# A change to a kernel

A Trainium2 kernel in raw Bass. Each change is traced through the code before it is run; then its result is given, and at the end why.

## The inputs

From the reference program:

~~~python
D_MODEL = 1024
BATCH = 1
SEQ = 512
DEPTH = 2
CTX_LEN = 256
GRID_W = 64
Q_BLOCK = 128
ROPE_THETA = 10000.0
EPS = 1e-6
F_GROUPS = 4
F_GROUP_DIM = 128
F_WIDTH = F_GROUPS * F_GROUP_DIM
MLA_HEADS = 8
MLA_Q_RANK = 256
MLA_KV_RANK = 256
MLA_NOPE_DIM = 64
MLA_ROPE_DIM = 32
MLA_QK_DIM = MLA_NOPE_DIM + MLA_ROPE_DIM
MLA_V_DIM = 64
MLA_WIDTH = MLA_HEADS * MLA_V_DIM
GQA_HEADS = 8
GQA_KV_HEADS = 2
GQA_GROUP = GQA_HEADS // GQA_KV_HEADS
GQA_HEAD_DIM = 64
GQA_WIDTH = GQA_HEADS * GQA_HEAD_DIM
GQA_KV_WIDTH = GQA_KV_HEADS * GQA_HEAD_DIM
N_BRANCHES = 3
D_FF = 4 * D_MODEL
N_MOD = 6
KV_COLS = MLA_KV_RANK + MLA_ROPE_DIM + 2 * GQA_KV_WIDTH
KV_SPLITS = (MLA_KV_RANK, MLA_KV_RANK + MLA_ROPE_DIM, MLA_KV_RANK + MLA_ROPE_DIM + GQA_KV_WIDTH)
REST_SPLITS = (F_WIDTH, F_WIDTH + MLA_Q_RANK, F_WIDTH + MLA_Q_RANK + GQA_WIDTH)
IN_COLS = KV_COLS + F_WIDTH + MLA_Q_RANK + GQA_WIDTH + N_BRANCHES * D_MODEL
HEAD_DIM = 64
N_A_LAYERS = DEPTH // 2
MEM_HEADS = 4
def setup_inputs(seed=0):
    out = dict(first_inputs(seed))
    for name, value in second_inputs(seed + 1).items():
        if name != "x":
            out[name + "_2"] = value
    return out
def setup_inputs(seed=0):
    import zlib
    import numpy as np
    out = dict(_drawn_inputs(seed))
    spreads = {}
    factors = {'ctx': 7.273,
     'b_ada': 4.072,
     'b_gate': 8.0,
     'mla_q_g': 8.0,
     'mla_kv_g': 8.0,
     'w_uq': 6.29,
     'w_uk': 6.879,
     'gqa_q_g': 8.0,
     'gqa_k_g': 8.0,
     'a_norm_2': 3.991,
     'a_q_norm_2': 8.0,
     'a_k_norm_2': 7.757,
     'a_lambda_q1_2': 3.689,
     'a_subln_2': 7.095,
     'kv_norm_2': 8.0,
     'b_norm_2': 8.0,
     'mem_norm_2': 8.0,
     'mem_q_norm_2': 8.0,
     'mem_k_norm_2': 8.0}
    for name, (base, spread) in spreads.items():
        noise = np.random.default_rng([zlib.crc32(name.encode()), seed]).standard_normal(out[name].shape)
        drawn = base * np.exp(spread * noise) if base else spread * noise
        out[name] = __import__('jax').numpy.asarray(drawn.astype(out[name].dtype))
    for name, factor in factors.items():
        out[name] = (out[name] * factor).astype(out[name].dtype)
    return out
~~~

## The kernel

This version passes the check below. Parts that the changes do not touch are left out, as marked.

~~~python
from collections import namedtuple
from contextlib import ExitStack, contextmanager
import itertools
from math import sqrt
import numpy as np
import concourse.bass as bass
from concourse import mybir
F32 = mybir.dt.float32
F32R = mybir.dt.float32r
I32 = mybir.dt.int32
ALU = mybir.AluOpType
ACT = mybir.ActivationFunctionType
AX_X = mybir.AxisListType.X
ds = bass.ds
P = 128
D = 1024
KD = D // P
S, M = 512, 256
T = S + M
XT, CT, NT = S // P, M // P, T // P
DEPTH = 2
EPS = 1e-6
H = 8
NOPE, ROT, QK = 64, 32, 96
HD = 64
KVH = 2
KV_COLS = 256 + ROT + 2 * KVH * HD
F_COL = KV_COLS
CQ_COL = F_COL + 512
QG_COL = CQ_COL + 256
GATE_COL = QG_COL + 512
REST = GATE_COL - KV_COLS
KR_COL, KG_COL, VG_COL = 256, 256 + ROT, 256 + ROT + KVH * HD
# ... lines 34 to 52 left out
        self.sem, self.n = sem, 0
class Chain:
    def __init__(self, sem):
        self.sem, self.base, self.k = sem, 0, 0
    def link(self, eng, ins):
        self.k += 1
        ins.then_inc(self.sem, 1)
        eng.wait_ge(self.sem, self.base + self.k)
# ... lines 61 to 73 left out
def bc(ap, axis, n):
    v = ap.unsqueeze(axis)
    shape = list(v.shape)
    shape[axis] = n
    return v.to_broadcast(shape)
def build(nc, A, out):
    ctx = ExitStack()
    with ctx:
        def sb(name, *shape, dt=F32):
            return ctx.enter_context(nc.sbuf_tensor(name, [P, *shape], dt))
        places = {}
# ... lines 85 to 89 left out
        def signal(name):
            return Signal(ctx.enter_context(nc.semaphore(name)))
        @contextmanager
        def block(join=True):
            yield Lanes(nc)
            if join:
                nc.all_engine_barrier()
        X = placed("X", NT, D)
        HT = placed("HT", KD, T)
        ring = [placed(f"ring{s}", SLOT) for s in range(SLOTS)]
        U = placed("U", 34128)
        ident = sb("ident", P)
        rope = sb("rope", XT, 96)
# ... lines 103 to 105 left out
        grow = sb("grow", 2, HD)
# ... lines 107 to 109 left out
        def view(at, *shape):
            n = int(np.prod(shape))
            v = U[:, at:at + n]
            if len(shape) == 2:
                return v.rearrange("p (a b) -> p a b", b=shape[1])
            if len(shape) == 3:
                return v.rearrange("p (a b c) -> p a b c", b=shape[1], c=shape[2])
            return v
        P1 = view(0, NT, GATE_COL)
        O = view(0, NT, D)
# ... lines 120 to 126 stand in the diff
        at_att = at_ft + 8 * T
        ATT = 30144 - at_att
        GB_ROWS = view(at_ft, 2, D)
        G_ROWS = view(at_ft + 2 * D, 2, D)
        at_xn = at_ft + 4 * D
        XN = view(at_xn, D)
        XN_SPARE = view(at_ft, D)
        ps = ctx.enter_context(nc.psum_tensor("ps", [P, 8, 512], F32))
# ... lines 135 to 140 left out
        mm_done = signal("mm_done")
        evac_done = signal("evac_done")
        act_done = signal("act_done")
        dve_done = signal("dve_done")
# ... lines 145 to 147 left out
        xn_ready = signal("xn_ready")
# ... lines 149 to 159 left out
        dft_loaded = signal("dft_loaded")
# ... lines 161 to 179 left out
        x_stored = signal("x_stored")
# ... lines 181 to 196 left out
        j_split = signal("j_split")
        v_rounded = signal("v_rounded")
        v_split = signal("v_split")
        o_taken = signal("o_taken")
# ... lines 201 to 206 stand in the diff
        p_cast = signal("p_cast")
        mac_loaded = [signal(f"mac_loaded{i}") for i in range(2)]
        mac_freed = signal("mac_freed")
        mac_summed = signal("mac_summed")
# ... lines 211 to 217 left out
        dve_chain = Chain(ctx.enter_context(nc.semaphore("dve_chain")))
# ... lines 219 to 224 left out
        def slot(s, k, n, at=0):
            return ring[s][:, at:at + k * n].rearrange("p (k n) -> p k n", n=n)
        def columns(w, k, width, base=0):
# ... lines 228 to 232 left out
        def split_operand(src, hi, lo, n):
            with block() as b:
                @b.scalar
                def _(act):
                    for k in range(KD):
                        act.activation(hi[:, k, 0:n], src[:, k, 0:n], ACT.Copy).then_inc(act_done.sem, 1)
                @b.vector
                def _(dve):
                    for k in range(KD):
                        dve.wait_ge(act_done.sem, act_done.n + k + 1)
                        last = dve.tensor_tensor(lo[:, k, 0:n], src[:, k, 0:n], hi[:, k, 0:n].bitcast(F32), ALU.subtract)
                    dve_chain.link(dve, last)
# ... lines 245 to 257 left out
        def gemm(G, mms, evac, depth, split=None, join=True, ready=None, loads=None, macs=None, behind=None, between=None, pieced=None, given=False, beside=None, middle=None):
            n, parts, issue = streams[at_stream[0]]
            at_stream[0] += 1
            with block(join) as b:
# ... lines 262 to 310 left out
                if split:
                    name, cols, hi, pieces, *more = split
                    scale = more[0] if more else (None, None)
# ... lines 314 to 377 left out
                    sp.dma_start(rope[:, :, :], A["rope"].rearrange("(t p) c -> p t c", p=P)).then_inc(loaded.sem, 16)
                @b.scalar
                def _(act):
                    cc = stat[:, 0:16].rearrange("p (k c) -> p k c", c=2)
                    with nc.allow_non_contiguous_dma("columns of the conditionings"):
                        act.dma_start(cc[:, :, 0:1], A["c"].rearrange("a (k p) -> p k a", p=P)).then_inc(c_loaded.sem, 16)
                        act.dma_start(cc[:, :, 1:2], A["c_ctx"].rearrange("(k p a) -> p k a", p=P, a=1)).then_inc(c_loaded.sem, 16)
                    act.wait_ge(c_loaded.sem, 32)
                    act.activation(stat[:, 16:32], stat[:, 0:16], ACT.Silu).then_inc(sil_ready.sem, 1)
                @b.gpsimd
                def _(pool):
                    for sg in credited:
                        pool.sem_inc(sg.sem, CREDIT)
                @b.vector
                def _(dve):
                    dve.memset(cst[:, 0:1], EPS)
                    dve.memset(cst[:, 1:2], 1.0)
                    for i in range(2):
                        for j in range(2):
                            dve.memset(pick[:, i, j:j + 1], 1.0 if i == j else 0.0)
# ... lines 398 to 403 left out
                def _(pe):
                    pe.wait_ge(bias_loaded.sem, 48)
                    for l in range(DEPTH):
                        last = pe.transpose(ps[:, 7, l * 6 * KD:(l + 1) * 6 * KD], BIAS[0:6 * KD, l, :],
                                            ident[0:6 * KD, 0:6 * KD])
                    last.then_inc(bias_turned.sem, 1)
                @b.vector
                def _(dve):
                    dve.wait_ge(bias_turned.sem, 1)
                    turned = ps[:, 7, 0:DEPTH * 6 * KD].rearrange("p (l j) -> p l j", l=DEPTH)
                    for c in range(2):
                        for part in range(6):
                            js = slice(part * KD, (part + 1) * KD)
                            last = dve.tensor_scalar(modc[:, :, js, c], turned[:, :, js], float(part % 3 == 1), None, ALU.add)
                    dve_chain.link(dve, last)
# ... lines 419 to 439 left out
                def _(dve):
                    dve.wait_ge(mod_turned.sem, 1)
                    m = modc[:, 0, 0:2 * KD, :]
                    dve.tensor_tensor(m, m, ps[:, 7, 0:4 * KD].rearrange("p (a b) -> p a b", b=2),
                                      ALU.add).then_inc(mod_ready.sem, 1)
# ... lines 445 to 566 left out
        ROOT = stat[:, 240:336]
        def inverse_root(dve, v, n):
            r, half = ROOT[:, 0:n], stat[:, 336:336 + n]
            dve_chain.link(dve, dve.reciprocal(r, r))
            dve_chain.link(dve, dve.tensor_tensor(half, r, r, ALU.mult))
            dve_chain.link(dve, dve.tensor_tensor(half, half, v, ALU.mult))
            dve_chain.link(dve, dve.tensor_scalar(half, half, -0.5, 1.5, ALU.mult, ALU.add))
            dve_chain.link(dve, dve.tensor_tensor(v, r, half, ALU.mult))
# ... lines 575 to 607 left out
        def turn_tile(pe, p, n, xn, bank, warm=0):
# ... lines 609 to 628 left out
        def place_in_halves(act, p, l, part, t, bank):
# ... lines 630 to 632 left out
            for half in range(2):
                ks = range(half * KD // 2, (half + 1) * KD // 2)
                for k in ks:
                    last = act.activation(HT[:, k, tokens], ps[:, bank + k // 4, k % 4 * P:(k % 4 + 1) * P], ACT.Identity,
                                          scale=modc[:, l, (part + 1) * KD + k, who:who + 1],
# ... lines 638 to 657 left out
        def gain_tile(act, p, n, t, bank):
            tokens = slice(t * P, (t + 1) * P)
            act.wait_ge(turn_done.sem, p.turned + n + 1)
            for k in range(KD):
                last = act.activation(HT[:, k, tokens], ps[:, bank + k // 4, k % 4 * P:(k % 4 + 1) * P], ACT.Identity,
                                      scale=gains[:, int(t >= XT), k:k + 1])
# ... lines 664 to 676 left out
        def first_ht():
            p = tile_pass(NT, NT)
            ada_biases()
            with block(False) as b:
# ... lines 681 to 691 left out
                def _(act):
# ... lines 693 to 696 left out
                    for t in range(NT):
# ... lines 698 to 700 left out
                        if t == 4:
                            act.wait_ge(ring_full[0].sem, 16)
                            for q in range(4):
                                act.activation(PROJECT_W[0][:, first_piece(q)], ring[0][:, first_piece(q)],
                                               ACT.Copy).then_inc(w_rounded[0].sem, 1)
                    copied(3)
                @b.gpsimd
                def _(pool):
                    for q in range(4):
                        pool.wait_ge(w_rounded[0].sem, q + 1)
                        pool.tensor_tensor(LO[0][:, first_piece(q)], ring[0][:, first_piece(q)],
                                           PROJECT_W[0][:, first_piece(q)].bitcast(F32), ALU.subtract).then_inc(w_split[0].sem, 1)
# ... lines 713 to 716 left out
                def _(sp):
                    store_hi(sp, p)
                @b.scalar
                def _(act):
                    act.wait_ge(mod_ready.sem, 1)
                    for t in range(NT):
                        place_tile(act, p, 0, 0, t, 2 * (t % 2), HALF)
                        act.wait_ge(half_placed.sem, t + 1)
                        round_tile(act, p, t)
                @b.gpsimd
                def _(pool):
                    for t in range(NT):
                        rest_tile(pool, p, t)
# ... lines 730 to 741 left out
        def half_beside(p):
            def halves(dve, u):
                if u == 0:
                    for t in range(NT):
                        place_half(dve, p, t)
# ... lines 747 to 753 stand in the diff
                                                                           *weight_parts(s, PROJECT_W, width, k, 0, width))])]
            def evac(b, n):
                @b.scalar
                def _(act):
                    def body(i):
# ... lines 759 to 857 stand in the diff
            dve_chain.link(dve, dve.tensor_reduce(sums, v, AX_X, ALU.add))
            dve_chain.link(dve, dve.tensor_scalar(sums, sums, 1.0 / width, EPS, ALU.mult, ALU.add))
        def turn(dve, src, first, second, cos, sin, tmps, done=None):
            a, c, d, e = tmps
            dve.tensor_tensor(a, first, cos, ALU.mult)
# ... lines 863 to 871 left out
        def tmp4(*shape, places=None):
            n = int(np.prod(shape))
            out = []
            for i in range(4):
# ... lines 876 to 880 left out
                out.append(v)
            return out
        def grouped(nt, nq):
            return (P1[:, 0:nt, KG_COL:VG_COL].rearrange("p t (h d) -> p t h d", d=HD),
# ... lines 885 to 908 stand in the diff
            places = [spare[:, at:at + S] for at in (0, S, 4 * T, 4 * T + S)]
            dve.tensor_tensor(kg, kg, bc(kg_sums, 3, HD), ALU.mult)
            dve_chain.link(dve, dve.tensor_tensor(qg, qg, bc(qg_sums, 3, HD), ALU.mult))
            for n, heads, src, g in ((nt, KVH, kg, 1), (nq, H, qg, 0)):
                gains = bc(bc(grow[:, g, :], 1, heads), 1, n)
                dve_chain.link(dve, dve.tensor_tensor(src, src, gains, ALU.mult))
            for heads, src in ((KVH, kg), (H, qg)):
                for t in range(0, XT, 2):
                    two = src[:, t:t + 2]
# ... lines 918 to 920 left out
        def latents(nt, nq):
            jobs = []
            for j in (2, 3, 0, 1):
                n, col = (nt, j * P) if j < 2 else (nq, CQ_COL + (j - 2) * P)
                jobs.append(([P1[:, t, col:col + P] for t in range(n)], j, n * P))
            with block(False) as b:
                @b.tensor
                def _(pe):
                    for n, (srcs, _, _) in enumerate(jobs):
                        pe.wait_ge(latents_scaled.sem, latents_scaled.n + 1 + n // 2)
                        pe.wait_ge(evac_done.sem, evac_done.n + n - 3)
                        for i, src in enumerate(srcs):
                            last = pe.transpose(ps[:, LATENT_BANKS[n] + i // 4, (i % 4) * P:(i % 4 + 1) * P], src, ident[:, :])
                        last.then_inc(mm_done.sem, 1)
                @b.scalar
                def _(act):
                    for n, (_, j, cols) in enumerate(jobs):
                        act.wait_ge(mm_done.sem, mm_done.n + n + 1)
                        src = ps[:, LATENT_BANKS[n]:LATENT_BANKS[n] + 2, :].rearrange("p a b -> p (a b)")[:, 0:cols]
                        act.activation(CTT[:, j, 0:cols], src, ACT.Identity,
                                       scale=gcol[:, j:j + 1]).then_inc(evac_done.sem, 1)
# ... lines 942 to 949 left out
        def up(nt, nq, sums_done):
# ... lines 951 to 953 left out
            groups = []
# ... lines 955 to 961 left out
            with block(False) as b:
                @b.tensor
                def _(pe):
# ... lines 965 to 967 left out
                    for g, (pairs, cols, _, _) in enumerate(groups):
# ... lines 969 to 971 left out
                        last.then_inc(mm_done.sem, 1)
                @b.scalar
                def _(act):
                    for g, (pairs, cols, dst, gain) in enumerate(groups):
                        act.wait_ge(mm_done.sem, mm_done.n + g + 1)
                        if g == 2 * nq:
                            act.wait_ge(kr_turned.sem, kr_turned.n)
# ... lines 979 to 981 left out
                        (act.activation(dst, src, ACT.Copy) if gain is None else
                         act.activation(dst, src, ACT.Copy, scale=gain)).then_inc(evac_done.sem, 1)
                @b.sync
                def _(sp):
                    sp.wait_ge(mm_done.sem, mm_done.n + len(groups))
                    for d in streams[at_stream[0]][2](sp, 0, 0):
                        d.then_inc(ring_full[0].sem, 16)
                @b.vector
                def _(dve):
                    dve.wait_ge(mm_done.sem, sums_done)
# ... lines 992 to 1000 left out
                    for t in range(0, XT, 2):
                        dve.wait_ge(evac_done.sem, evac_done.n + 2 * t + 4)
                        two = qm[:, t:t + 2]
                        turn(dve, two, two[:, :, :, 64:80], two[:, :, :, 80:96], bc(rope[:, t:t + 2, 0:16], 2, H),
                             bc(rope[:, t:t + 2, 16:32], 2, H),
                             [view(at_pr + i * 256, 2, H, 16) for i in range(4)], q_turned if t == XT - 2 else None)
                @b.gpsimd
# ... lines 1008 to 1013 stand in the diff
            ones_ready.n += 1
            q_turned.n += 1
            for s in range(2):
                ring_full[s].n += 16 * parts
            mm_done.n += len(groups)
            evac_done.n += len(groups)
        HB = 3
        PART = KD * 96
        homes = [("X", 0), ("X", 4 * T), ("U", at_ft + 4 * T)]
        QH, QL, KH, KL = [[rounded_view(f"{name}{i}", where, at + n * T, T) for i, (where, at) in enumerate(homes)]
# ... lines 1024 to 1031 left out
        NM = view(at_pr + 3072, 2, NT)
# ... lines 1033 to 1044 left out
        def attend(l, nq):
# ... lines 1046 to 1055 left out
            row = lambda h: QH[h % HB][QK:QK + 1] if mla(h) else QL[h % HB][HD:HD + 1]
# ... lines 1057 to 1092 left out
            def early(*kinds):
# ... lines 1094 to 1404 left out
        def gated(l, nq, macs):
            halves = [(0, 512), (512, T)] if nq == NT else [(0, 512)]
            G, N, H2 = 3 * len(halves), KD, 2 * KD
# ... lines 1408 to 1432 left out
            def mms(s, g, d, u):
# ... lines 1434 to 1452 left out
            def evac(b, n):
                @b.scalar
                def _(act):
# ... lines 1456 to 1468 left out
                    for u in range(n):
                        for g, (br, (c0, c1)) in enumerate(order(u)):
                            act.wait_ge(mm_done.sem, mm_done.n + u * G + g + 1)
                            act.wait_ge(evac_done.sem, evac_done.n + u * G + g)
                            act.activation(SIG[c0 // 512][:, 0:c1 - c0], ps[:, 2 * (g % 3), 0:c1 - c0], ACT.Sigmoid,
                                           bias=bgate[:, 0, ds(u + br * KD, 1)]).then_inc(act_done.sem, 1)
# ... lines 1475 to 1492 left out
                def _(dve):
                    for j in range(KD):
                        dve.wait_ge(ot_rounded.sem, ot_rounded.n + j + 1)
                        dve.tensor_tensor(OT_LO[:, j, 0:nq * P], OT[:, j, 0:nq * P], OT_HI[:, j, 0:nq * P].bitcast(F32),
                                          ALU.subtract).then_inc(ot_split.sem, 1)
                    for u in range(n):
                        begun = set()
                        for g, (br, (c0, c1)) in enumerate(order(u)):
                            dve.wait_ge(act_done.sem, act_done.n + u * G + g + 1)
                            gate, y = SIG[c0 // 512][:, 0:c1 - c0], ps[:, 2 * (g % 3) + 1, 0:c1 - c0]
                            mix = MIX[:, u, c0:c1]
                            if c0 in begun:
                                dve_chain.link(dve, dve.tensor_tensor(gate, gate, y, ALU.mult))
                                dve.wait_ge(evac_done.sem, evac_done.n + u * G + g)
                                dve.tensor_tensor(mix, mix, gate, ALU.add).then_inc(evac_done.sem, 1)
# ... lines 1508 to 1510 left out
                            if g == 1:
                                macs.take(dve, u - 1)
                                macs.pieces(dve, u, 0, 2)
                            if g == 2:
                                macs.pieces(dve, u, 2, 4)
# ... lines 1516 to 1521 stand in the diff
                free(0)
                sp.dma_start(slot(0, KD, 512), rows(A["w_o"][l])[:, :, 0:512]).then_inc(ring_full[0].sem, 16)
                def residual():
                    sp.wait_ge(mm_done.sem, mm_done.n + N * G - len(halves))
                    x_again(sp, l)
                free(1, residual)
                sp.wait_ge(mac_stored.sem, 16 * (macs.row_base + 2))
                for who in range(2 - l):
                    sp.dma_start(G_ROWS[:, who, :], mod_d[l, who, 2 * D:3 * D].partition_broadcast(P)).then_inc(g_loaded.sem, 16)
# ... lines 1531 to 1559 left out
        def mix_norm(l, nq, G, macs):
            order = [(0, 0), (1, 0), (0, 1), (1, 1)] + [(t, h) for t in range(2, nq) for h in range(2)]
            turned_after = {(2, 1): 0, (3, 0): 1} if l else {(t, 0): t - 2 for t in range(2, nq)}
            place = {th: i for i, th in enumerate(order)}
# ... lines 1564 to 1569 left out
            with block(False) as b:
# ... lines 1571 to 1628 left out
                def _(act):
                    act.wait_ge(mixed.sem, mixed_now)
                    def first_weights():
                        act.wait_ge(ring_full[1].sem, ring_full[1].n + 16)
                        for q in range(W_PIECES // 2):
                            two = slice(q * 2 * WN // W_PIECES, (q + 1) * 2 * WN // W_PIECES)
# ... lines 1635 to 1685 left out
        CH = 4
        CHUNKS = DFF // (CH * P)
        WN = KD * CH * P
        W_PIECES = 8
# ... lines 1690 to 1699 left out
        def w2_chunk(sp, l, s, c, halves=1):
# ... lines 1701 to 1705 left out
        def mlp(l, nq, mix, wo_done_at):
# ... lines 1707 to 1709 left out
            G, Z = CH * nh, 2 * nq
# ... lines 1711 to 1768 left out
                    def _(sp):
                        sp.dma_start(x_d, X[:, 0:XT, :]).then_inc(x_stored.sem, 16)
# ... lines 1771 to 2017 left out
        MK = [X[:, XT:NT, 0:512], view(18432, CT, 512)]
# ... lines 2019 to 2101 left out
        def project2(tiles, width, src, dst, w_hi=None, join=True, ready=None, bank=0, behind=None, beside=None,
                     gain=None, by=("vector", "vector"), between=None, given=False):
# ... lines 2104 to 2128 left out
        def features(tiles, src, dst, func, w_hi, by="vector", beside=None, hi=None, lo=None, scale=1.0, join=True, gain=None,
                     ready=None, behind=None, bank=0, between=None, middle=None, loads=None):
# ... lines 2131 to 2147 left out
                    def _(pool):
                        for g in range(2 * tiles):
                            pool.wait_ge(evac_done.sem, evac_done.n + g + 1)
                            pool.tensor_tensor(lo[:, g, :], dst[:, g, :], hi[g][:, :].bitcast(F32), ALU.subtract)
# ... lines 2152 to 2171 left out
            def squares(self, dve, which):
                for i in which:
                    src, v = self.groups[i][0], self.sums[i]
                    for t in range(0, src.shape[1], 2):
                        two, sq = src[:, t:t + 2], self.spare(0, src[:, t:t + 2].shape[1:])
                        dve_chain.link(dve, dve.tensor_tensor(sq, two, two, ALU.mult))
                        dve_chain.link(dve, dve.tensor_reduce(v[:, t:t + 2], sq, AX_X, ALU.add))
# ... lines 2179 to 2265 left out
                    def _(act):
                        self.round(act, 1)
# ... lines 2268 to 2303 left out
            def turn(self, pe, t):
                turn_tile(pe, self.p, t, self.source(t), self.bank(t))
# ... lines 2306 to 2620 left out
            def ends(c):
                return c if jobs[c].mem else c + 1
# ... lines 2623 to 2627 left out
            def sums_at(c):
                return base[c + 1] if pairs else (5, 5, 7, 8)[c]
# ... lines 2630 to 3178 left out
            def behind(dve, slot_index):
                if slot_index == 0:
                    dve.wait_ge(evac_done.sem, made)
                    norms.squares(dve, range(2))
                    norms.means(dve)
                    norms.normed(dve)
                    norms.gained(dve)
                    dve.sem_inc(heads_normed.sem, 1)
# ... lines 3187 to 3197 left out
        def values_and_entry(entry):
# ... lines 3199 to 3205 left out
            def behind(dve, slot_index):
                if slot_index == 1:
                    entry.norm(dve, XT + 1)
            def beside(act, slot_index, g):
# ... lines 3210 to 3239 left out
                def _(act):
                    entry.place(act, XT + 1)
                @b.gpsimd
                def _(pool):
                    for t in range(XT, NT):
                        entry.rest(pool, t)
        def memory_and_queries(split_b, entry):
            def mms(s, g, d):
# ... lines 3248 to 3256 left out
            def evac(b, n):
                @b.scalar
                def _(act):
                    for s in range(2):
                        for g in range(4):
                            act.wait_ge(mm_done.sem, mm_done.n + s * 4 + g + 1)
                            dst = QM2[:, g, :] if s else MK[1][:, g % 2, g // 2 * 256:g // 2 * 256 + 256]
                            act.activation(dst, ps[:, g, 0:256], ACT.Copy).then_inc(evac_done.sem, 1)
            def ready(pe, g):
# ... lines 3266 to 3273 left out
        def gates_ahead(tiles, src, dst, w_hi, between, middle, beside, loads):
            with block(False) as b:
                @b.scalar
                def _(act):
                    act.wait_ge(ring_full[0].sem, ring_full[0].n + 16)
                    for q in range(4):
                        piece = slice(q * tiles * 2 * P, (q + 1) * tiles * 2 * P)
                        act.activation(w_hi[0][:, piece], ring[0][:, piece], ACT.Copy).then_inc(w_rounded[0].sem, 1)
# ... lines 3282 to 3303 left out
        now = first_ht()
        for l in range(DEPTH):
            last = l == DEPTH - 1
            nq = XT if last else NT
            def ready(pe, g):
                if l:
                    last_turn(pe, g, 2, XN)
                elif g + 2 < NT:
                    pe.wait_ge(half_placed.sem, g + 1)
                    turn_tile(pe, now, g + 2, XNS[:, g + 2, :], 2 * (g % 2))
                pe.wait_ge(ht_ready.sem, now.ht + g + 1)
            early = Macs([(1, part, half) for part in (0, 1) for half in range(2)], 2, 0, 1) if l == 0 else None
# ... lines 3316 to 3323 stand in the diff
            up(NT, nq, sums_done)
            attend(l, nq)
            macs = Macs([(l, part, half) for part in (2, 3, 4, 5) for half in range(2)], 1 if last else 2, 7)
            G = gated(l, nq, macs)
            mix, wo_done_at = mix_norm(l, nq, G, macs)
            now = mlp(l, nq, mix, wo_done_at)
        second_block()
def constants():
    def angles(d_rot):
        n = d_rot // 4
        freqs = (10000.0 ** (-np.arange(n, dtype=np.float32) / n)).astype(np.float32)
        r = np.repeat(np.arange(S // 64), 64).astype(np.float32)
        c = np.tile(np.arange(64), S // 64).astype(np.float32)
# ... lines 3337 to 3343 stand in the diff
    never = np.full((P, P), -2.0 ** 100)
    causal = np.concatenate([np.eye(P), np.where(k > q, never, 0), never, np.where(k < q, never, 0)], 1)
    sticks = np.concatenate([np.eye(P), np.where(k > q, 0, never), np.where(q >= k, -1, 0), np.full((P, P), -1)], 1)
    frequencies = (500000.0 ** (-np.arange(0, R2, 2, dtype=np.float32) / R2)).astype(np.float32)
    return {
        "sticks": sticks.astype(np.float32),
        "causal": causal.astype(np.float32),
# ... lines 3351 to 3357 stand in the diff
    import concourse.bacc as bacc
    from concourse.bass_utils import run_bass_kernel_spmd as run
    nc = bacc.Bacc("TRN2", target_bir_lowering=False, num_devices=1, dynamic_dma_scratch_size=1024)
    arrays, aps = {}, {}
# ... lines 3362 to 3369 left out
~~~

## The check

Each version is built for the chip and then run in the instruction-level simulator with its race detector on. The run must end, and the outputs must be finite and agree with the reference within bounds. A version can fail by a data race, a semaphore race, a deadlock, NaN or inf, wrong values, a read of memory that it has not written, or a refusal by the build. The simulator fills memory that was never written with NaN and refuses most reads of bytes that still belong to an earlier tile.

## Change 1, to the kernel above

~~~diff
--- before.py
+++ after.py
@@ -120,7 +120,11 @@
         MIX = view(0, KD, T)
         at_ot = NT * GATE_COL
         OT = view(at_ot, KD, T)
-        DFT = X[:, 0:XT, :].rearrange("p t (a n) -> p (t a) n", n=S)
+        spectrum = X[:, :, :].rearrange("p t d -> p (t d)")
+        DFT = spectrum[:, 0:2 * S].rearrange("p (e a n) -> p e a n", e=2, a=2)
+        DFT_C = spectrum[:, 2 * S:2 * S + M].rearrange("p (e n) -> p e n", e=2)
+        FOLD = spectrum[:, 2 * D:4 * D].rearrange("p (e a d) -> p e a d", e=2, a=2)
+        FOLD_C = spectrum[:, 4 * D:5 * D].rearrange("p (e d) -> p e d", e=2)
         at_ft = at_ot + KD * T
         FT = view(at_ft, 4, T)
         CTT = view(at_ft + 4 * T, 4, T)
@@ -201,6 +205,8 @@
         ones_ready = signal("ones_ready")
         q_turned = signal("q_turned")
         latents_scaled = signal("latents_scaled")
+        folded = signal("folded")
+        ft_ready = signal("ft_ready")
         kr_turned = signal("kr_turned")
         r_ready = signal("r_ready")
         w1_free = signal("w1_free")
@@ -747,7 +753,8 @@
             return halves
         HT_HI = rounded_view("ht_hi", "U", at_ot, KD, T)
         PROJECT_W = [rounded_view(f"project_w_hi{s}", "U", at_xn + D + s * KD * 320, KD * 320) for s in range(SLOTS)]
-        def project(nt, width, col, dst, join=True, ready=None, macs=None, given=False, beside=None, more=False):
+        def project(nt, width, col, dst, join=True, ready=None, macs=None, given=False, beside=None, more=False, behind=None,
+                    rooted=None):
             def mms(s, g, d):
                 tokens = slice(g * P, (g + 1) * P)
                 return [(4 + d, width, [p for k in range(KD) for p in parts(HT_HI[:, k, tokens], HT_LO[:, k, tokens],
@@ -759,99 +766,140 @@
                         for s in range(2):
                             for g in range(nt):
                                 d = s * nt + g
+                                if rooted:
+                                    rooted(act, i * 2 + s, g)
                                 act.wait_ge(mm_done.sem, i * (2 * nt) + mm_done.n + d + 1)
                                 act.activation(dst[:, g, ds(i * (2 * width) + col + s * width, width)],
                                                ps[:, 4 + d % 4, 0:width], ACT.Copy).then_inc(evac_done.sem, 1)
                     loop(n, body)
-            gemm(nt, mms, evac, 4, (("vector", "vector"), KD * width, PROJECT_W, 4), join, ready, None, macs, given=given, beside=beside)
+            gemm(nt, mms, evac, 4, (("vector", "vector"), KD * width, PROJECT_W, 4), join, ready, None, macs, behind, given=given, beside=beside)
             if macs and not more:
                 macs.pe(nc.tensor, 3)
                 macs.take(nc.vector, 3)
                 macs.all_taken(nc.tensor)
-        AB = [view(at_ft + 4 * T + 2 * P + i * 2 * S, 2, S) for i in range(2)]
+        AB = view(at_ft + 4 * T + 2 * P, 4, S)
+        AB_C = view(28864, 4, M)
+        PQ = [view(27840 + i * S, S) for i in range(2)]
         TRIG = view(at_ft + 4 * T, 2, P)
-        def fourier_loads(now):
+        def fourier_loads(now, nq):
             sp = nc.sync
             sp.wait_ge(xn_ready.sem, now.xn + NT)
             sp.wait_ge(x_stored.sem, x_stored.n)
-            sp.dma_start(DFT, A["dft_tokens"].rearrange("(t p) n -> p t n", p=P)).then_inc(dft_loaded.sem, 16)
+            sp.dma_start(spectrum[:, 0:2 * S + M], A["dft_tokens"]).then_inc(dft_loaded.sem, 16)
             sp.dma_start(TRIG[:, :, :], A["dft_features"].rearrange("(t p) n -> p t n", p=P)).then_inc(dft_loaded.sem, 16)
             dft_loaded.n += 32
+            halves_made = evac_done.n + 2 * nq
+            with block(False) as b:
+                @b.gpsimd
+                def _(pool):
+                    pool.wait_ge(xn_ready.sem, now.xn + NT)
+                    pool.wait_ge(x_stored.sem, x_stored.n)
+                    pool.wait_ge(evac_done.sem, halves_made)
+                    f = P1[:, :, F_COL:F_COL + 512]
+                    for e, op in enumerate((ALU.add, ALU.subtract)):
+                        pool.tensor_tensor(FOLD[:, e], f[:, 0:2], f[:, 2:4], op).then_inc(folded.sem, 1)
+                    if nq > XT:
+                        for e, op in enumerate((ALU.add, ALU.subtract)):
+                            pool.tensor_tensor(FOLD_C[:, e], f[:, 4], f[:, 5], op).then_inc(folded.sem, 1)
+            folded.n += 2 + 2 * (nq > XT)
         def fourier(nt):
-            groups = [(0, XT, S, 1, f) for f in range(4)] + [(XT, CT, M, S // M, f) for f in range(4) if nt > XT]
+            groups = [(0, f) for f in range(4)] + [(1, f) for f in range(4) if nt > XT]
             N = len(groups)
-            root_first = N == XT
-            def sums_at(i, trig):
-                return 2 * i + trig + 1 + max(0, i - 1)
-            def transform_at(i):
-                return 2 * min(i + 2, N) + i + 1
+            steps = [("sums", 0)]
+            for i in range(N):
+                steps += [("sums", i + 1)] if i + 1 < N else []
+                steps += [("transform", i)]
+            steps += [("ends", N)]
+            at = {step: n + 1 for n, step in enumerate(steps)}
+            ft_0 = ft_ready.n
+            def spectrum_of(c, f):
+                return AB_C[:, f, :] if c else AB[:, f, :]
             with block(False) as b:
                 @b.tensor
                 def _(pe):
                     def sums(i):
-                        t0, n, toks, step, f = groups[i]
+                        c, f = groups[i]
+                        n = (M if c else S) // 2
+                        feats = slice(f * P, (f + 1) * P)
+                        if i >= 4:
+                            pe.wait_ge(evac_done.sem, evac_done.n + at["sums", i - 4])
+                        for e in range(2):
+                            for a in range(1 if c else 2):
+                                last = pe.matmul(ps[:, i % 4, e * n:(e + 1) * n],
+                                                 FOLD_C[:, e, feats] if c else FOLD[:, e, a, feats],
+                                                 DFT_C[:, e, :] if c else DFT[:, e, a, :],
+                                                 start=(a == 0), stop=(a == (0 if c else 1)))
+                        last.then_inc(mm_done.sem, 1)
+                    def transform(i):
+                        c, f = groups[i]
+                        n = (M if c else S) // 2
+                        pe.wait_ge(evac_done.sem, evac_done.n + at["sums", i])
+                        if i >= 2:
+                            pe.wait_ge(evac_done.sem, evac_done.n + at["transform", i - 2])
+                        x = spectrum_of(c, f).rearrange("p (e n) -> p e n", e=2)
                         for trig in range(2):
-                            if i >= 2:
-                                pe.wait_ge(evac_done.sem, evac_done.n + sums_at(i - 2, trig))
-                            for k in range(n):
-                                last = pe.matmul(ps[:, 2 * (i % 2) + trig, 0:toks // 2 + 1],
-                                                 P1[:, t0 + k, F_COL + f * P:F_COL + (f + 1) * P],
-                                                 DFT[:, trig * XT + k, 0:S // 2 + 1:step],
-                                                 start=(k == 0), stop=(k == n - 1))
-                            last.then_inc(mm_done.sem, 1)
-                    def transform(i):
-                        toks = groups[i][2]
-                        pe.wait_ge(evac_done.sem, evac_done.n + sums_at(i, 1))
-                        for trig in range(2):
-                            last = pe.matmul(ps[:, 4 + i % 2, 0:toks], TRIG[:, trig, :], AB[i % 2][:, trig, 0:toks],
-                                             start=(trig == 0), stop=(trig == 1))
+                            last = pe.matmul(ps[:, 4 + i % 2, trig * n:(trig + 1) * n], TRIG[:, trig, :],
+                                             x[:, :, trig * n // 2:(trig + 1) * n // 2], start=True, stop=True)
+                        last.then_inc(mm_done.sem, 1)
+                    def ends(i):
+                        pe.wait_ge(evac_done.sem, evac_done.n + at["transform", i - 2])
+                        last = pe.matmul(ps[:, 4 + i % 2, 0:8], TRIG[:, 0, :], AB[:, :, 0:S // 4 + 1:S // 4], start=True, stop=True)
+                        if nt > XT:
+                            last = pe.matmul(ps[:, 4 + i % 2, 8:16], TRIG[:, 0, :], AB_C[:, :, 0:M // 4 + 1:M // 4], start=True,
+                                             stop=True)
                         last.then_inc(mm_done.sem, 1)
                     pe.wait_ge(dft_loaded.sem, dft_loaded.n)
-                    pe.wait_ge(evac_done.sem, evac_done.n)
-                    for i in range(N + 1):
-                        if i < N:
-                            sums(i)
-                        if i:
-                            transform(i - 1)
+                    pe.wait_ge(folded.sem, folded.n)
+                    for kind, i in steps:
+                        sums(i) if kind == "sums" else transform(i) if kind == "transform" else ends(i)
                 prepare_vector(b, NT, nt)
                 @b.scalar
                 def _(act):
-                    def sums(i):
-                        t0, n, toks, step, f = groups[i]
-                        half = toks // 2
-                        for trig in range(2):
-                            src, to = ps[:, 2 * (i % 2) + trig], AB[i % 2][:, trig]
-                            act.wait_ge(mm_done.sem, mm_done.n + sums_at(i, trig))
-                            act.activation(to[:, 0:half + 1], src[:, 0:half + 1], ACT.Copy, scale=sqrt(step))
-                            act.activation(to[:, half + 1:toks], src[:, half - 1:0:-1], ACT.Copy,
-                                           scale=(1 - 2 * trig) * sqrt(step)).then_inc(evac_done.sem, 1)
-                    def transform(i):
-                        t0, n, toks, step, f = groups[i]
-                        act.wait_ge(mm_done.sem, mm_done.n + transform_at(i))
-                        act.activation(FT[:, f, t0 * P:t0 * P + toks], ps[:, 4 + i % 2, 0:toks],
-                                       ACT.Copy).then_inc(evac_done.sem, 1)
-                    def roots():
-                        act.wait_ge(dve_done.sem, dve_done.n + 1)
-                        act.activation(ROOT[:, 0:72], RS[:, 0:72], ACT.Sqrt).then_inc(act_done.sem, 1)
-                    for i in range(N + 1):
-                        if i == 3 and root_first:
-                            roots()
-                        if i < N:
-                            sums(i)
-                        if i == 3 and not root_first:
-                            roots()
-                        if i:
-                            transform(i - 1)
+                    for kind, i in steps:
+                        act.wait_ge(mm_done.sem, mm_done.n + at[kind, i])
+                        if (kind, i) == ("transform", 0):
+                            act.wait_ge(kr_turned.sem, kr_turned.n + 1)
+                        if kind == "sums":
+                            c, f = groups[i]
+                            to = spectrum_of(c, f)
+                            act.activation(to, ps[:, i % 4, 0:to.shape[1]], ACT.Copy).then_inc(evac_done.sem, 1)
+                        elif kind == "transform":
+                            n = M if groups[i][0] else S
+                            if i >= 2:
+                                act.wait_ge(ft_ready.sem, ft_0 + i - 1)
+                            act.activation(PQ[i % 2][:, 0:n], ps[:, 4 + i % 2, 0:n], ACT.Copy).then_inc(evac_done.sem, 1)
+                        else:
+                            two = ps[:, 4 + i % 2, 0:16].rearrange("p (c f e) -> p c f e", c=2, e=2)
+                            last = act.activation(FT[:, :, 0:S // 2 + 1:S // 2], two[:, 0], ACT.Copy)
+                            if nt > XT:
+                                last = act.activation(FT[:, :, S:S + M // 2 + 1:M // 2], two[:, 1], ACT.Copy)
+                            last.then_inc(evac_done.sem, 1)
+                    act.wait_ge(dve_done.sem, dve_done.n + 1)
+                    act.activation(ROOT[:, 0:60], RS[:, 12:72], ACT.Sqrt).then_inc(act_done.sem, 1)
+                @b.gpsimd
+                def _(pool):
+                    for i, (c, f) in enumerate(groups):
+                        n = M if c else S
+                        out = FT[:, f, S:T] if c else FT[:, f, 0:S]
+                        p, q = [PQ[i % 2][:, trig * n // 2:(trig + 1) * n // 2] for trig in range(2)]
+                        pool.wait_ge(evac_done.sem, evac_done.n + at["transform", i])
+                        for e in range(2):
+                            k = slice(e * n // 4 + 1 - e, (e + 1) * n // 4)
+                            pool.tensor_tensor(out[:, 2 - e:n // 2:2], p[:, k], q[:, k], ALU.add)
+                            last = pool.tensor_tensor(out[:, n - 2 + e:n // 2:-2], p[:, k], q[:, k], ALU.subtract)
+                        last.then_inc(ft_ready.sem, 1)
             act_done.n += 1
             dve_done.n += 1
-            mm_done.n += 3 * N
-            evac_done.n += 3 * N
-            return mm_done.n - 3 * N + sums_at(N - 1, 1)
+            sums_done = mm_done.n + at["sums", N - 1]
+            mm_done.n += len(steps)
+            evac_done.n += len(steps)
+            ft_ready.n += N
+            return sums_done
         RS = stat[:, 128:128 + 96]
         TMP = view(at_att, 6144)
-        def squares(dve, src, sums, width):
+        def squares(dve, src, sums, width, place=None):
             shape = list(src.shape)[1:]
-            v = TMP[:, 0:int(np.prod(shape))]
+            v = (TMP if place is None else place)[:, 0:int(np.prod(shape))]
             v = (v.rearrange("p (a b c) -> p a b c", b=shape[1], c=shape[2]) if len(shape) == 3
                  else v.rearrange("p (a b) -> p a b", b=shape[1]))
             dve_chain.link(dve, dve.tensor_tensor(v, src, src, ALU.mult))
@@ -885,24 +933,44 @@
                     P1[:, 0:nq, QG_COL:GATE_COL].rearrange("p t (h d) -> p t h d", d=HD),
                     RS[:, 12:12 + 2 * nt].rearrange("p (a b) -> p a b", b=2),
                     RS[:, 24:24 + 8 * nq].rearrange("p (a b) -> p a b", b=8))
+        EARLY = view(27984, 1536)
+        def latents_early(nq):
+            ckv = P1[:, 0:NT, 0:256]
+            cq = P1[:, 0:nq, CQ_COL:CQ_COL + 256]
+            made = evac_done.n + 3 * nq
+            sums_made, rooted = dve_done.n + 1, act_done.n + 1
+            def behind(dve, slot_index):
+                if slot_index != 3:
+                    return
+                dve.wait_ge(evac_done.sem, made)
+                dve_chain.link(dve, dve.memset(RS[:, 0:72], 1.0))
+                squares(dve, ckv, RS[:, 0:NT], 256, EARLY)
+                squares(dve, cq, RS[:, 6:6 + nq], 256, EARLY)
+                dve.tensor_scalar(grow[:, 0, :], grow[:, 0, :], HD ** -0.5, None, ALU.mult).then_inc(dve_done.sem, 1)
+                dve.wait_ge(act_done.sem, rooted)
+                inverse_root(dve, RS[:, 0:12], 12)
+                dve.tensor_tensor(cq, cq, bc(RS[:, 6:6 + nq], 2, 256), ALU.mult).then_inc(latents_scaled.sem, 1)
+                dve.tensor_tensor(ckv, ckv, bc(RS[:, 0:NT], 2, 256), ALU.mult).then_inc(latents_scaled.sem, 1)
+                kr = P1[:, 0:XT, KR_COL:KR_COL + ROT]
+                turn(dve, kr, kr[:, :, 0:16], kr[:, :, 16:32], rope[:, :, 0:16], rope[:, :, 16:32],
+                     tmp4(XT, 16, places=[EARLY[:, i * 64:(i + 1) * 64] for i in range(4)]), kr_turned)
+            def root_early(act, slot_index, g):
+                if slot_index == 3 and g == 2:
+                    act.wait_ge(dve_done.sem, sums_made)
+                    act.activation(ROOT[:, 0:12], RS[:, 0:12], ACT.Sqrt).then_inc(act_done.sem, 1)
+            dve_done.n += 1
+            act_done.n += 1
+            return behind, root_early
         def prepare_vector(b, nt, nq):
             kg, qg, kg_sums, qg_sums = grouped(nt, nq)
-            ckv = P1[:, 0:nt, 0:256]
-            cq = P1[:, 0:nq, CQ_COL:CQ_COL + 256]
-            sums = [(ckv, RS[:, 0:nt], 256), (cq, RS[:, 6:6 + nq], 256), (kg, kg_sums, HD), (qg, qg_sums, HD)]
             @b.vector
             def _(dve):
                 dve.wait_ge(evac_done.sem, evac_done.n)
-                dve_chain.link(dve, dve.memset(RS[:, 0:72], 1.0))
-                for src, dst, width in sums:
-                    squares(dve, src, dst, width)
-                dve.tensor_scalar(grow[:, 0, :], grow[:, 0, :], HD ** -0.5, None, ALU.mult).then_inc(dve_done.sem, 1)
+                squares(dve, kg, kg_sums, HD)
+                squares(dve, qg, qg_sums, HD)
+                dve.sem_inc(dve_done.sem, 1)
                 dve.wait_ge(act_done.sem, act_done.n + 1)
-                inverse_root(dve, RS[:, 0:72], 72)
-                dve.tensor_tensor(cq, cq, bc(RS[:, 6:6 + nq], 2, 256), ALU.mult).then_inc(latents_scaled.sem, 1)
-                dve.tensor_tensor(ckv, ckv, bc(RS[:, 0:nt], 2, 256), ALU.mult).then_inc(latents_scaled.sem, 1)
-                kr = P1[:, 0:XT, KR_COL:KR_COL + ROT]
-                turn(dve, kr, kr[:, :, 0:16], kr[:, :, 16:32], rope[:, :, 0:16], rope[:, :, 16:32], tmp4(XT, 16), kr_turned)
+                inverse_root(dve, RS[:, 12:72], 60)
         def grouped_heads(dve, nt, nq):
             kg, qg, kg_sums, qg_sums = grouped(nt, nq)
             spare = X[:, :, :].rearrange("p t d -> p (t d)")
@@ -1008,6 +1076,7 @@
                 def _(pool):
                     kr = P1[:, 0:nt, KR_COL:KR_COL + ROT]
                     pool.wait_ge(kr_turned.sem, kr_turned.n)
+                    pool.wait_ge(dve_done.sem, dve_done.n)
                     for h in range(H):
                         last = pool.tensor_copy(KF[:, 0:nt, h, NOPE:QK], kr)
                     last.then_inc(ones_ready.sem, 1)
@@ -1516,6 +1585,7 @@
             def ready(pe, g):
                 if g == 0:
                     pe.wait_ge(hi_back.sem, hi_back.n)
+                    pe.wait_ge(ft_ready.sem, ft_ready.n)
                 if g in (1, 2):
                     pe.wait_ge(ot_split.sem, ot_split.n + 4 * g)
             def loads(sp, free):
@@ -3316,8 +3386,9 @@
             project(NT, KV_COLS // 2, 0, P1, False, ready, early, True, None if l else half_beside(now), True)
             if early:
                 early.first = -1
-            fourier_loads(now)
-            project(nq, REST // 4, KV_COLS, P1, False, macs=early)
+            fourier_loads(now, nq)
+            behind, root_early = latents_early(nq)
+            project(nq, REST // 4, KV_COLS, P1, False, macs=early, behind=behind, rooted=root_early)
             sums_done = fourier(nq)
             kr_turned.n += 1
             latents(NT, nq)
@@ -3337,7 +3408,15 @@
         a = np.concatenate([r[:, None] * freqs, c[:, None] * freqs], -1)
         return np.cos(a), np.sin(a)
     rope = np.concatenate([*angles(ROT), *angles(HD)], -1).astype(np.float32)
-    s = np.outer(np.arange(S), np.arange(S)) % S * (2 * np.pi / S)
+    def spectrum(n, gain):
+        row, out = np.arange(n // 2), []
+        for e in range(2):
+            angle = np.outer(row, np.arange(e, n // 2, 2)) % n * (2 * np.pi / n)
+            sine = np.sin(angle)
+            if e == 0:
+                sine[:, 0] = 1 - 2 * (row % 2)
+            out.append(gain * np.concatenate([np.cos(angle), sine], 1).reshape(-1, P, n // 2).transpose(1, 0, 2).reshape(P, -1))
+        return out
     f = np.outer(np.arange(P), np.arange(P)) % P * (2 * np.pi / P)
     scale = 1.0 / sqrt(S * P)
     q, k = np.mgrid[0:P, 0:P]
@@ -3351,7 +3430,7 @@
         "frequencies": frequencies,
         "ident": np.eye(P, dtype=np.float32),
         "rope": rope,
-        "dft_tokens": np.concatenate([np.cos(s), np.sin(s)]).astype(np.float32),
+        "dft_tokens": np.concatenate([*spectrum(S, 1.0), *spectrum(M, sqrt(S / M))], 1).astype(np.float32),
         "dft_features": (np.concatenate([np.cos(f), -np.sin(f)]) * scale).astype(np.float32),
     }
 def kernel(**inputs):
~~~

### Trace

1. Hunks in order.
- X views: DFT is words 0:1024, DFT_C 1024:1280, FOLD 2048:4096, FOLD_C 4096:5120.
- Semaphores `folded` and `ft_ready` are added.
- `project` gains `behind` (DVE) and `rooted` (ScalarE).
- AB becomes four 512-word spectra; AB_C and PQ are new U views; a Pool fold block is added.
- `fourier` is rewritten: banks 0-3 for sums, 4-5 for transforms, Pool recombination into FT.
- `squares` gains a place. `latents_early` takes the cq, ckv and kr work, using EARLY.
- `up`: Pool waits on `dve_done`. `gated`: PE waits on `ft_ready`. The layer loop and constants follow.

2. Constants against shapes. For n=512 each parity has 256 rows and 128 cosine plus 128 sine columns. Reshape gives (2,128,256), transposed to 128x512. Two parities give 1024; n=256 gives 2x128. The total of 1280 equals `2*S+M`, and the inner order (e, a, n) matches DFT. The load closes.

3. Arithmetic. Even frequencies need f[n]+f[n+256] and odd ones the difference; `f[:, 0:2], f[:, 2:4]` supplies both as [P,2,512]. For e=0, `k` is 1:128 (127 elements) and `out[:, 2:256:2]` has 127; the mirror 510 down to 258 also has 127. For e=1, `k` is 128:256, the targets are 1..255 and 511..257, 128 each. TRIG row 1 holds -sin, so p+q is frequency k and p-q is -k. Frequencies 0 and 256 are missing: `sine[:, 0] = 1 - 2 * (row % 2)` stores the alternating sum in column 128 of the even half, and `AB[:, :, 0:129:128]` takes both. For 256 tokens the columns are 0 and 64, targets 512 and 640. The gain sqrt(S/M) replaces the old `sqrt(step)`. The values agree.

4. Sums on PE. Group 0 writes bank 0, columns 0:256 for e=0 over a=0,1, then 256:512 for e=1. Does the second `start` destroy the first half? By the Trainium skill's PSUM page first_mm clears bits, not data, and the e=0 group has finished accumulating. Context groups write 0:128 and 128:256. No harm.

5. Transform operands. At i=0 the rhs is `x[:, :, 0:128]`, [P,2,128], for a [P,256] output; both have 256 elements, below one bank. The ends matmul has [P,4,2] against [P,8]. Element counts agree; whether the builder wants equal ranks cannot be read from the printed lines.

6. Counts with N=8: sums0=1, sums1=2, T0=3, sums2=4, T1=5, and so on to sums7=14, T6=15, T7=16, ends=17. PE sums4 reuses bank 0 after `at["sums", 0]`; T2 reuses bank 4 after T0; ends reuses bank 4 after T6. With N=4: sums3=6, T2=7, T3=8, ends=9. ScalarE follows the same list, each step increments both semaphores once, and `len(steps)` is added. Closed.

7. The removed wait `pe.wait_ge(evac_done.sem, evac_done.n)`. Project evacuates banks 4-7, sums write 0-3. T0 writes bank 4 after sums0 is evacuated, which ScalarE does after all project evacuations. Early macs end with `macs.all_taken(nc.tensor)`. FOLD is covered by `folded.n`. No bank is left open.

8. `latents` waits `evac_done.n + n - 3`. At n=0 this is now "sums7 evacuated", so banks 0-3 are free; n=1 adds T6, n=2 T7, n=3 ends. LATENT_BANKS is left out. In the old order T(N-1), bank 5, was pending at n=2, so the pair holding bank 5 could safely come only at n=3, where everything is done now too. A pair 3,4 would be the exception; the line is not printed.

9. Fold timing. Slots are 320 wide: 544:864, 864:1184, 1184:1504, 1504:1824. F spans 544:1056, hence two slots, and `halves_made` is +2*nq (12 or 8). X must be free: Pool waits `xn_ready` and `x_stored`. FOLD_C covers X tile 4 only in layer 0, where tile 4 was not overwritten so early before; homes ("X", 4*T) already covers words 3072:6144 later, so the tile was not kept. In `up` DVE reuses X words 0:1024 and 3072:4096 after `sums_done`, which now names the last sum. Ordered.

10. Early latents. cq ends at 1312, in slot 2, and `made` is +3*nq. Could ScalarE and DVE wait on each other? `root_early` at slot 3, g=2 needs `dve_done`; inside `behind` DVE waits only for the evacuations of slots 0-2 before it, then waits `act_done`. A cycle needs DVE to split slot 3's weights after `behind`; gemm's body is left out, and the name and the older callbacks fit a call after the split. `loop` must also pass a plain integer i; not printed.

11. RS and ROOT. The memset sets RS 0:72 once; the late pass fills 12:72 in layer 0 and 12:56 in layer 1, and `inverse_root(..., RS[:, 12:72], 60)` matches `ROOT[:, 0:60]`. The bare `dve.sem_inc` fires from the sequencer, and the Trainium skill's PSUM page warns that such an increment is no completion signal. Here the preceding `squares` ends in a `dve_chain.link`, which waits for completion, so the sums are written.

12. U addresses. at_att is 23232; late TMP use ends at 26304. AB is 20416:22464, the same span as before. EARLY is 27984:29520, PQ 27840:28864, AB_C 28864:29888. EARLY overlaps PQ and AB_C. Does ScalarE write them while DVE still uses EARLY? `act.wait_ge(kr_turned.sem, kr_turned.n + 1)` precedes T0's PQ write, and AB_C is first written at sums4, later in the same stream. Ordered. Whether other hidden views occupy EARLY during slot 3 cannot be seen.

13. PQ reuse. T2 writes PQ[0] after `ft_ready` reaches ft_0+1, posted by group 0's last subtract. The GPSIMD page says consecutive Pool instructions are no barrier between cores, but all operands here lie on each core's own partitions and no Pool read depends on another core's write. After `fourier`, Pool may lag while ScalarE and DVE enter `up`. KF, if it has NT*8*96=4608 words at at_att, ends exactly at 27840; its placement, and at_pr's, is left out. Pool's own `ones_ready` comes behind its PQ reads.

14. The moved `kr_turned` no longer implies TMP is free. Pool now waits `dve_done.n` before writing KF, and ScalarE already waited `dve_done.n + 1` for the late roots. Both replacements hold.

15. FT. Pool skips columns 0, 256, 512 and 640, and ScalarE writes only those, so the bytes are disjoint. The gated matmul waits `ft_ready.n` at g=0; the ends copies precede the latents' evacuations on ScalarE, which PE awaits. GPSIMD touches only SBUF here. Covered.

16. Weighing. No printed line shows a fault. The riskiest new access is the PQ write over EARLY, closed by the `kr_turned` wait in step 12. Remaining doubts are hidden: gemm's position for `behind`, at_pr and other U views against PQ and EARLY, and rank rules for matmul. A pass is forecast, with a data race the next most likely outcome.

Verdict before the run: it passes the check (chance of passing: 69 in 100).

### Result

The version passed the check. It also gave the right result on a Trainium2 chip.

## Why change 1 passed

A near version failed with a data race:

~~~text
RaceCondition: Single-core race (core 0)
WRITE(U) without proper synchronization with prior op READ(U) which is DVE instruction #225, but this WRITE is only synchronized with DVE instructions through #213.
Prior Instruction I-2016 : DVE TensorTensor wait:S[dve_chain]>=98 out=[dt.float32@U_set+256:[[34128, 128], [1824, 4], [1, 16]]] in=[dt.float32@U_set+27984:[[34128, 128], [1, 64]], dt.float32@U_set+28048:[[34128, 128], [1, 64]]] op=AluOpType.subtract 
Current Instruction I-2112 : ACT Activation wait:S[mm_done]>=71 out=[dt.float32@U_set+27840:[[34128, 128], [1, 512]]] in=[dt.float32@ps_set+2048:[[4096, 128], [1, 512]], 0, 1, 0] func=ActivationFunctionType.Copy  update:S[evac_done]++1
~~~

From that version to this one:

~~~diff
--- before.py
+++ after.py
@@ -858,4 +858,6 @@
                     for kind, i in steps:
                         act.wait_ge(mm_done.sem, mm_done.n + at[kind, i])
+                        if (kind, i) == ("transform", 0):
+                            act.wait_ge(kr_turned.sem, kr_turned.n + 1)
                         if kind == "sums":
                             c, f = groups[i]
@@ -1075,4 +1077,5 @@
                     kr = P1[:, 0:nt, KR_COL:KR_COL + ROT]
                     pool.wait_ge(kr_turned.sem, kr_turned.n)
+                    pool.wait_ge(dve_done.sem, dve_done.n)
                     for h in range(H):
                         last = pool.tensor_copy(KF[:, 0:nt, h, NOPE:QK], kr)
~~~

The change is sound. It could most easily have broken on shared scratch. `latents_early` turns kr through four 64-word pieces of `EARLY = view(27984, 1536)`, words 27984:28240. `PQ[0]`, from `view(27840 + i * S, S)`, is 27840:28352 and covers all four. DVE reads the scratch at the end of `behind`, while ScalarE writes `PQ` in `fourier`.

The near version's message names this pair. A DVE subtract reads 27984 and 28048, 64 words each, and puts its result in the kr columns (`U_set+256`). A ScalarE copy out of bank 4 (`ps_set+2048`) writes 512 words at 27840. It was ordered only after DVE #213; the reader was #225, so its `mm_done` wait did not cover that reader. In the printed lines PE's sums wait on the DFT load and the folds, not on the kr turn.

The added `act.wait_ge(kr_turned.sem, kr_turned.n + 1)` at `("transform", 0)` supplies that order. The other added line holds back Pool's `KF` copies in `up` and cannot order this ScalarE write. `kr_turned.n` grows only after `fourier` returns, so `+ 1` names this layer's turn. `AB_C` at 28864:29888 also meets `EARLY`, but sums 4 is step 8 on ScalarE, behind transform 0 at step 3.

The rule, from the message and the Trainium skill's overview: engines run independently, so a write over another engine's reads needs a semaphore between them. In the old kernel `PQ` did not exist.

The trace in hindsight. The forecast was right. Step 12 decided it: it found the overlap of `EARLY` with `PQ` and `AB_C`, and closed it with the `kr_turned` wait that the near version lacked. The addresses, the 127 and 128 element counts, the 17 and 9 steps, and the `latents` thresholds 14 to 17 recount as stated.

The pass settles, for the check, step 5's doubt on matmul ranks. It also shows no fault from what steps 8, 10 and 13 left open: `LATENT_BANKS`, where gemm calls `behind`, whether `loop` passes a plain integer, and where KF and `at_pr` lie. Those parts rested on left-out lines. The chip run gave the right result as well.

To carry over. When work moves earlier onto new scratch that overlaps a later stage's buffer, intersect the word ranges and find the semaphore wait that orders the later writer after the last reader on the other engine. A wait on a third engine's progress need not cover that reader.
